# A change to a kernel

A Trainium2 kernel in raw Bass. Each change is traced through the code before it is run; then its result is given, and at the end why.

## The inputs

From the reference program:

~~~python
D_MODEL = 2048
BATCH = 1
SEQ = 256
DEPTH = 1
ATTN_WIDTH = D_MODEL // 2
ATTN_HEAD_DIM = 128
ATTN_HEADS = ATTN_WIDTH // ATTN_HEAD_DIM
DILATED_BRANCHES = ((128, 1), (512, 4), (2048, 16))
ROPE_THETA = 500000.0
ROPE_DIM = ATTN_HEAD_DIM // 4
HG_WIDTH = D_MODEL - ATTN_WIDTH
HG_EXPAND = 128
HG_HEADS = HG_WIDTH // HG_EXPAND
HG_CHUNK = 64
MIX_WIDTH = ATTN_WIDTH + HG_WIDTH
IN_COLS = 3 * ATTN_WIDTH + 4 * HG_WIDTH
D_FF = 4 * D_MODEL
N_MOD = 6
EPS = 1e-6
N_MIXERS = 3
SB_HEADS = 16
SB_HEAD_DIM = D_MODEL // SB_HEADS
SB_WIDTH = SB_HEADS * SB_HEAD_DIM
Q_BLOCK = 128
GM_CHUNK = 128
GM_GROUPS = 16
GM_WIDTH = D_MODEL
GM_GROUP_DIM = GM_WIDTH // GM_GROUPS
SSD_INNER = 2 * D_MODEL
SSD_HEAD_DIM = 64
SSD_HEADS = SSD_INNER // SSD_HEAD_DIM
SSD_GROUPS = 8
SSD_HPG = SSD_HEADS // SSD_GROUPS
SSD_STATE = 128
SSD_CONV = 4
SSD_CHUNK = 128
SSD_CONV_DIM = SSD_INNER + 2 * SSD_GROUPS * SSD_STATE
SSD_PROJ = SSD_INNER + SSD_CONV_DIM + SSD_HEADS
def setup_inputs(seed=0):
    out = dict(first_inputs(seed))
    for name, value in second_inputs(seed + 1).items():
        if name != "x":
            out[name + "_2"] = value
    return out
def setup_inputs(seed=0):
    import zlib
    import numpy as np
    out = dict(_drawn_inputs(seed))
    spreads = {}
    factors = {'norm1_w': 4.108,
     'q_norm_w': 8.0,
     'k_norm_w': 8.0,
     'attn_out_norm_w': 4.353,
     'hg_lb_logits': 6.899,
     'hg_norm_w': 6.569,
     'norm_mix_g_2': 4.396,
     'norm_mlp_g_2': 3.654,
     'sb_q_norm_g_2': 8.0,
     'sb_k_norm_g_2': 8.0}
    for name, (base, spread) in spreads.items():
        noise = np.random.default_rng([zlib.crc32(name.encode()), seed]).standard_normal(out[name].shape)
        drawn = base * np.exp(spread * noise) if base else spread * noise
        out[name] = __import__('jax').numpy.asarray(drawn.astype(out[name].dtype))
    for name, factor in factors.items():
        out[name] = (out[name] * factor).astype(out[name].dtype)
    return out
~~~

## The kernel

This version passes the check below. Parts that the changes do not touch are left out, as marked.

~~~python
from contextlib import ExitStack
import concourse.bass as bass
import numpy as np
from concourse import mybir
F32 = mybir.dt.float32
F32R = mybir.dt.float32r
I32 = mybir.dt.int32
U8 = mybir.dt.uint8
ALU = mybir.AluOpType
ACT = mybir.ActivationFunctionType
AX_X = mybir.AxisListType.X
P = 128
S, D = 256, 2048
T = S // P
KT = D // P
NC_ = 512
CH = 4
HD = 128
# ... lines 19 to 22 left out
EPS = 1e-6
HALF = HD // 8
# ... lines 25 to 30 left out
MLP0 = OUT0 + D // NC_
QKV0 = MLP0 + 2 * NU
WO0 = QKV0 + 3 * SB_GROUPS
MLP1 = WO0 + D // NC_
END = MLP1 + 2 * NU
RA = {"b_ada": (0, 96), "norm1": (96, 16), "norm2": (112, 16)}
RB = {"attn_out": (0, 8), "hgw": (8, 1), "lb": (9, 16), "nmix": (25, 16), "nmlp": (41, 16), "c": (57, 16)}
NRB = 73
SHIFT1, SCALE1, GATE1, SHIFT2, SCALE2, GATE2 = range(6)
ADA_BLOCKS = 4 * D // NC_
OUT_EARLY, WO_EARLY = 9, 9
ADA_EARLY = ADA_BLOCKS - D // NC_
ADA_SLOTS = 4 * ADA_EARLY
# ... lines 44 to 55 stand in the diff
    last = 2 * ADA_SLOTS
    return range(min(before(slot), last), min(before(slot + 1), last))
# ... lines 58 to 63 stand in the diff
ALL = tuple(range(KT // 2))
PIECES_BEFORE = {0: 0, 1: 4, 2: 6}
MIX_JOBS = 2 + HG_GROUPS + 2 * AT_GROUPS
POWER_OF = {0: 1, 1: 2 + 2 * AT_GROUPS, 2: MIX_JOBS + 1, 3: MIX_JOBS + 2, 5: MIX_JOBS + 3 + 2 * SB_GROUPS}
LEVELS = (1, 2, 4, 8, 16)
WIDTHS = (0, 1, 2, 4, 8, 16, 32, 64, 128)
NFINE = 1 + len(LEVELS)
NLV = len(WIDTHS)
MLP_LOOPS = ((0, 5), (5, 6), (6, NU // 2 - 1)), ((0, NU // 2 - 1),)
def build(nc, a, out):
    ctx = ExitStack()
    with ctx:
# ... lines 76 to 79 left out
        X = sb("X", [P, T, D])
# ... lines 81 to 84 left out
        ident, ones = sb("ident", [P, P]), sb("ones", [P, P])
        neg_s = sb("neg_s", [P, P])
        below, above = sb("below", [P, P]), sb("above", [P, P])
        count, maskadd = sb("count", [P, 3 * P]), sb("maskadd", [P, 3 * P])
        lv_mask = sb("lv_mask", [P, len(LEVELS), P], U8)
        wq_b, wk_b = sb("wq_b", [P, P]), sb("wk_b", [P, P])
        colA, colB = sb("colA", [P, P]), sb("colB", [P, NRB])
        mod = sb("mod", [P, 6, KT])
        g1, g2, gmix, zero_c, one_c = (sb(n, [P, KT]) for n in ("g1", "g2", "gmix", "zero_c", "one_c"))
        sc = sb("sc", [P, KT])
# ... lines 95 to 97 left out
        ssq, rstd, mhalf = sb("ssq", [P, 8]), sb("rstd", [P, 8]), sb("mhalf", [P, 8])
# ... lines 99 to 102 left out
        ada_part = sb("ada_part", [P, ADA_BLOCKS, NC_ // 32])
# ... lines 104 to 110 left out
        AM = sb("AM", [P, 3, GH, P], c=over)
# ... lines 112 to 114 left out
        MS = sb("MS", [P, 2, D], c=start)
        ada_raw = sb("ada_raw", [P, CH, D], c=start)
        turned = sb("turned", [P, 2, NC_], c=start)
# ... lines 118 to 124 left out
        Y0 = raw[:, 2:4, :, :].rearrange("p j k n -> p j (k n)")
        VN = V1[:, :, 0:NC_]
        V1_heads = V1[:, :, :].rearrange("p t (h e) -> p t h e", e=HD + 1)
        setup = MS[:, :, :].rearrange("p a n -> p (a n)")
        PS = ctx.enter_context(nc.psum_tensor("PS", [P, 8, NC_], F32))
        params_in, pos_in, bcast_in, x_in = sem("params_in"), sem("pos_in"), sem("bcast_in"), sem("x_in")
# ... lines 131 to 133 left out
        pool_const, dve_const, act_const, pe_const = (sem(n) for n in ("pool_const", "dve_const", "act_const", "pe_const"))
        ada_in = [sem(f"ada_in{j}") for j in range(CH)]
        ada_used, ada_pe, ada_sum, arg_rdy = sem("ada_used"), sem("ada_pe"), sem("ada_sum"), sem("arg_rdy")
# ... lines 137 to 139 left out
        ring_used, sel_rdy, mod_mm, mod_rdy = (sem(n) for n in ("ring_used", "sel_rdy", "mod_mm", "mod_rdy"))
        sum_rdy, rstd_rdy = sem("sum_rdy"), sem("rstd_rdy")
        y_rdy, x_done, row_rdy = sem("y_rdy"), sem("x_done"), sem("row_rdy")
        g_rdy, a_tr, a_hi, a_lo = sem("g_rdy"), sem("a_tr"), sem("a_hi"), sem("a_lo")
# ... lines 144 to 158 left out
        def bank(i, lo=0, hi=NC_):
            return PS[:, i, lo:hi]
# ... lines 161 to 167 left out
        def split_lo(dve, B, j):
            dve.wait_ge(hi_rdy, 4 * B + j + 1)
            dve.tensor_tensor(w_lo[:, j, :, :], raw[:, j, :, :], w_hi[:, j, :, :].bitcast(F32),
                              ALU.subtract).then_inc(lo_rdy, 1)
        def chunk(pe, B, j, pair, hi, lo, start, stop, half=None):
            pe.wait_ge(lo_rdy, 4 * B + j + 1)
            for t in range(T):
                for k in range(CH):
                    h, l = hi(k, t), lo(k, t)
                    first, last = start and k == 0, stop and k == CH - 1
                    pe.matmul(bank(pair + t), h, w_hi[:, j, k, :], start=first, stop=False)
                    pe.matmul(bank(pair + t), h, w_lo[:, j, k, :], start=False, stop=False)
                    mm = pe.matmul(bank(pair + t), l, w_hi[:, j, k, :], start=False, stop=last)
                if half is not None and t == 0:
                    mm.then_inc(half, 1)
            mm.then_inc(chunk_done, 1)
        def square_chunk(pe, B0, order, pos, take, half=None):
            b, k = order[pos]
            mine = [x for x, (b_, _) in enumerate(order) if b_ == b]
# ... lines 187 to 198 left out
        def a_chunk(pe, B, j, pair, turned=None):
            if turned is not None:
                pe.wait_ge(a_lo, KT // 2 * turned + 2 * (j + 1))
            chunk(pe, B, j, pair, lambda k, t: A_hi[:, CH * j + k, P * t:P * t + P],
                  lambda k, t: A_lo[:, CH * j + k, P * t:P * t + P], j == 0, j == CH - 1)
        def turn_pe(pe, n, src, steps=ALL, first=0, banks=WIDE):
            for pos, i in enumerate(steps):
                if n in PIECES_BEFORE and pos % 2 == 0 and n != 1:
                    pe.wait_ge(y_rdy, PIECES_BEFORE[n] + pos // 2 + 1)
                if pos >= len(banks):
                    pe.wait_ge(a_lo, KT // 2 * n + first + pos - len(banks) + 1)
                for q in range(4):
                    kt, t = 2 * i + q // 2, q % 2
                    mm = pe.transpose(bank(banks[pos % len(banks)], P * q, P * q + P), src[:, t, kt * P:kt * P + P], ident[:, :])
                mm.then_inc(a_tr, 1)
        def block_steps(b):
            return {"steps": (2 * b, 2 * b + 1), "first": 2 * b}
        def normalise(act, src, dst, c):
            for t in range(T):
                cols = slice(NC_ * c, NC_ * c + NC_)
                ins = act.activation(dst[:, t, cols], src[:, t, cols], ACT.Copy, scale=rstd[:, t:t + 1])
            ins.then_inc(y_rdy, 1)
        def columns(i, k):
            return slice(S * k, S * k + S), slice(2 * i + k, 2 * i + k + 1)
        def turn_act(act, n, g, s=None, tmp=None, steps=ALL, first=0, banks=WIDE, norm=None, between=None):
            if norm:
                act.wait_ge(rstd_rdy, POWER_OF[n])
                for c in (0, 1):
                    normalise(act, *norm, c)
            for pos, i in enumerate(steps):
# ... lines 229 to 234 stand in the diff
                for k in range(2):
                    c, kt = columns(i, k)
                    if s is None:
                        ins = act.activation(hi[:, c], src[:, c], ACT.Copy, scale=g[:, kt])
                    else:
                        act.activation(tmp[:, pos % 2, c], src[:, c], ACT.Identity, bias=s[:, kt], scale=g[:, kt])
                if s is not None:
                    act.drain()
                    ins = act.activation(hi, tmp[:, pos % 2, :], ACT.Copy)
                ins.then_inc(a_hi, 1)
                if between and pos in between:
                    between[pos]()
        def turn_dve(dve, n, g, s=None, tmp=None, steps=ALL, first=0, banks=WIDE, between=None):
            dve.drain()
            for pos, i in enumerate(steps):
                dve.wait_ge(a_hi, KT // 2 * n + first + pos + 1)
# ... lines 251 to 266 left out
        jobs = Jobs()
        def rsqrt(dve, w, mul, add, meanwhile=None):
            dve.drain()
            dve.tensor_scalar(ssq[:, 0:w], ssq[:, 0:w], mul, add, ALU.mult, ALU.add).then_inc(sum_rdy, 1)
            jobs.n += 1
            if meanwhile:
                meanwhile()
            dve.wait_ge(rstd_rdy, jobs.base + jobs.n)
        block = ctx.enter_context(nc.Block())
        @block.sync
        def _(sp):
            pa, pb = setup[:, 0:P], setup[:, P:2 * P]
            rows = [(pa, RA["b_ada"], a["b_ada"]), (pa, RA["norm1"], a["norm1_w"]), (pa, RA["norm2"], a["norm2_w"]),
                    (pb, RB["attn_out"], a["attn_out_norm_w"]), (pb, RB["hgw"], a["hg_norm_w"]),
                    (pb, RB["lb"], a["hg_lb_logits"]), (pb, RB["nmix"], a["norm_mix_g_2"]),
                    (pb, RB["nmlp"], a["norm_mlp_g_2"]), (pb, RB["c"], a["c"])]
            for tile, (r0, n), src in rows:
                sp.dma_start(tile[r0:r0 + n, :], src.rearrange("a (r p) -> (a r) p", p=P)).then_inc(params_in, 16)
# ... lines 285 to 291 stand in the diff
                if not isinstance(B, int) or B >= 1:
                    sp.wait_ge(lo_rdy, 4 * (B - 1) + j + 1)
                sp.dma_start(raw[:, j, :, :], src).then_inc(raw_in[j], 16)
            w_in = a["w_in"].rearrange("a (j k p) n -> p (a j) k n", j=CH, p=P)
            w_cols_at0 = proj_columns()
            def load_at0(n):
                b, k = AT0_ORDER[n]
                load(n // CH, n % CH, w_in[:, k, :, w_cols_at0[b]:w_cols_at0[b] + NC_])
# ... lines 300 to 313 stand in the diff
                            sp.dma_start(w_cols[:, i:i + 1], a[name].rearrange("a (p b) -> (a p) b", b=1)).then_inc(bcast_in, 16)
                    if (h, k) in LOADS_AFTER:
                        load_at0(LOADS_AFTER[h, k])
# ... lines 317 to 319 left out
            sp.wait_ge(a_tr, KT // 2)
            def ada_load(q):
                if q >= CH:
                    sp.wait_ge(ring_used, q - CH + 1)
                sp.dma_start(ada_ring[:, q % CH, :], ada_b[:, q % KT, D // NC_ + q // KT, :]).then_inc(ring_in[q % CH], 16)
# ... lines 325 to 333 left out
            def square(B0, w, order, ada):
                v = w.rearrange("a (j k p) (b n) -> p (a j) k b n", j=CH, p=P, n=NC_)
                for pos, (b, k) in enumerate(order):
# ... lines 337 to 341 left out
                    if ada and pos == 2 * CH - 1:
# ... lines 343 to 345 left out
                        sp.wait_ge(ring_used, 8 * ADA_EARLY)
                        sp.dma_start(X[:, :, :], a["x"].rearrange("a (t p) d -> p (a t) d", p=P)).then_inc(x_in, 16)
            def mlp(M, w1, w2, gates):
# ... lines 349 to 357 left out
                def gate_rows(k, half):
                    if not isinstance(k, int):
                        sp.wait_ge(gate_w_used, k - 1)
                    sp.dma_start(gate_w[:, half, :], ada_g[:, k, GATE2, :]).then_inc(gate_w_in[half], 16)
                up(M, 0)
                first = KT // 2 + 1 if gates else 0
                if gates:
# ... lines 365 to 375 left out
                    sp.wait_ge(gate_w_used, KT - 1)
                    sp.dma_start(gate_w[:, 0, :], a["b_ada"][0:1, GATE2 * D:(GATE2 + 1) * D].to_broadcast([P, D])).then_inc(gate_w_in[0], 16)
# ... lines 378 to 385 left out
            sp.dma_start(wq_b[:, 0:1], a["sb_q_norm_g_2"].rearrange("a (p b) -> (a p) b", b=1)).then_inc(sbw_in, 16)
            sp.dma_start(wk_b[:, 0:1], a["sb_k_norm_g_2"].rearrange("a (p b) -> (a p) b", b=1)).then_inc(sbw_in, 16)
# ... lines 388 to 393 left out
            for b in range(D // NC_):
                cols = slice(NC_ * b, NC_ * b + NC_)
                sp.wait_ge(acc_read, 4 * 2 * NU + 2 * 2 - 3 + b)
                sp.dma_start(out[:, :, cols].rearrange("a (t p) n -> p (a t) n", p=P), X[:, :, cols]).then_inc(stored, 16)
            sp.wait_ge(stored, 16 * D // NC_)
        ints = setup[:, 256:1024].bitcast(I32)
        dist, tmp_i = ints[:, 0:384], ints[:, 384:768]
        rows_i, cols_i, xor_i = (setup[:, c:c + P].bitcast(I32) for c in (1024, 1152, 1280))
        f_a, f_b = setup[:, 1408:1792], setup[:, 1792:2176]
        invf = setup[:, 2176:2176 + HALF]
        pos_i = rt[:, 0, 0:T].bitcast(I32)
        ang = setup[:, 2304:2304 + T * HALF].rearrange("p (t f) -> p t f", t=T)
        kk = setup[:, 2432:2432 + T * HALF].rearrange("p (t f) -> p t f", t=T)
        posf, lbt = setup[:, 2500:2502], setup[:, 2560:2584]
# ... lines 408 to 410 left out
        def _(pool):
# ... lines 412 to 434 left out
            def power(i):
                pool.wait_ge(sum_rdy, i + 1)
                pool.tensor_tensor(rstd[:, :], ssq[:, :], mhalf[:, :], ALU.pow).then_inc(rstd_rdy, 1)
# ... lines 438 to 445 left out
        def _(act):
            act.wait_ge(dve_const, 1)
            act.activation(sc[:, :], colB[:, RB["c"][0]:NRB], ACT.Sigmoid).then_inc(act_const, 1)
            act.wait_ge(dve_const, 2)
            act.activation(lbt[:, 0:16], lbt[:, 0:16], ACT.Exp).then_inc(act_const, 1)
            act.wait_ge(dve_const, 3)
            act.activation(sin[:, :, :], ang, ACT.Sin).then_inc(act_const, 1)
            act.activation(cos[:, :, :], ang, ACT.Sin, scale=0.5).then_inc(act_const, 1)
# ... lines 454 to 518 left out
            def norm_rows(n, which, dst):
                act.wait_ge(rstd_rdy, 2 + 2 * n + which)
# ... lines 521 to 556 left out
            def at_stage(n, B0, s, stick):
# ... lines 558 to 566 left out
                if not stick and s >= 4 and s % 2 == 0 and s <= 2 * GH + 2:
                    h = s // 2 - 2
                    act.wait_ge(rl_rdy, 4 * n + h + 1)
                    for t in range(T):
                        c0 = (HD + 1) * t
# ... lines 572 to 596 left out
                        act.activation(AMf[:, 0:384], bank(7, 0, 384), ACT.Copy).then_inc(pT_rdy, 1)
            act.wait_ge(rstd_rdy, POWER_OF[0])
            for c in range(4):
# ... lines 600 to 611 stand in the diff
            for i, (kind, idx, B0, nb) in enumerate(groups):
                for s in range(0 if i else HEAD, CH * nb):
                    if i:
                        pk, pi, pB, _ = groups[i - 1]
                        hg_stage(pi, pB, s) if pk == "hg" else at_stage(pi, pB, s, False)
# ... lines 617 to 620 left out
                    if kind == "hg" and idx == 0 and s == 15:
                        act.wait_ge(rstd_rdy, POWER_OF[1])
# ... lines 623 to 648 left out
            def mlp(m, M):
# ... lines 650 to 663 left out
                def turn(U, par):
                    act.wait_ge(h_tr, U + 1)
                    act.activation(H_hi[:, par, :, :].rearrange("p k s -> p (k s)"), PS[:, 6:8, :],
                                   ACT.Copy).then_inc(h_hi, 1)
                def down(B, U, par, end=False):
                    for j in range(CH):
                        if not end:
                            split_hi(act, B + 1, j)
                        if j == 1 and par is not None:
                            turn(U + 1, par)
                for j in range(CH):
                    split_hi(act, M + 1, j)
                if m:
                    act.wait_ge(rstd_rdy, POWER_OF[5])
                relu(M, NU * m, pairs[2])
                for j in range(CH):
                    split_hi(act, M + 2, j)
                    if j == 1:
                        turn(NU * m, 0)
                relu(M + 1, NU * m + 1, 0)
                down(M + 2, NU * m, 1)
                with act.Fori(0, NU // 2 - 1) as i:
# ... lines 686 to 692 stand in the diff
                split_hi(act, QKV0, j)
            for b in (0, 1):
                turn_act(act, 3, colB[:, RB["nmix"][0]:RB["nmix"][0] + KT], banks=(6, 7) if b else (0, 1), **block_steps(b))
            for b in (2, 3):
                split_hi(act, QKV0, b)
                turn_act(act, 3, colB[:, RB["nmix"][0]:RB["nmix"][0] + KT], banks=(6, 7) if b else (0, 1), **block_steps(b))
            def sb_group(g, first):
                B0 = QKV0 + 3 * g
                for s in range(12):
                    if not first:
# ... lines 703 to 709 left out
            turn_act(act, 4, one_c, steps=LATE4, first=len(EARLY4), banks=NARROW)
            for j in range(CH):
                split_hi(act, WO0 + 3, j)
            for b in range(4):
                split_hi(act, MLP1, b)
                turn_act(act, 5, colB[:, RB["nmlp"][0]:RB["nmlp"][0] + KT], banks=NARROW, **block_steps(b))
            mlp(1, MLP1)
# ... lines 717 to 727 stand in the diff
                    xs = X[:, t, NC_ * b:NC_ * (b + 1)]
                    d()
                    dve.tensor_tensor_reduce(rtf, xs, xs, 1.0, 0.0, ALU.mult, ALU.add, ssq_blocks[:, b, t:t + 1])
            def root_of_blocks():
                d()
                dve.tensor_reduce(ssq[:, 0:T], ssq_blocks[:, :, :].rearrange("p b t -> p t b"), AX_X, ALU.add)
                rsqrt(dve, T, 1.0 / D, EPS)
            dve.memset(ssq[:, :], 1.0)
            dve.wait_ge(pool_const, N_CONST)
            for mask, dst in ((3, f_a), (15, f_b)):
# ... lines 738 to 741 left out
            dve.scalar_tensor_tensor(out=f_a, in0=dist, scalar=float(S + P), in1=f_a, op0=ALU.is_le, op1=ALU.add)
            d()
            dve.tensor_tensor(f_a, f_a, f_b, ALU.add)
            d()
            dve.scalar_tensor_tensor(out=count[:, :], in0=dist, scalar=float(S), in1=f_a, op0=ALU.is_ge, op1=ALU.mult)
# ... lines 747 to 750 left out
            for c in (2, 3):
                dve.tensor_scalar(f_b, count[:, :], float(c), float(np.log(c)), ALU.is_equal, ALU.mult)
                d()
# ... lines 754 to 769 stand in the diff
            d()
            l0 = RB["lb"][0]
            dve.tensor_tensor(lbt[:, 16:24], colB[:, l0:l0 + 8], colB[:, l0 + 8:l0 + 16], ALU.max)
# ... lines 773 to 799 stand in the diff
                dve.tensor_copy(gmix[:, 0:8], colB[:, 0:8])
                dve.tensor_scalar(gmix[:, 8:16], one_c[:, 0:8], colB[:, 8:9], None, ALU.mult)
                dve.tensor_tensor(cos[:, :, :], cos[:, :, :], cos[:, :, :], ALU.mult)
# ... lines 803 to 811 left out
                for i, w in enumerate((wq_b, wk_b)):
                    for j, (z, h) in enumerate(((cos, 0), (sin, 1), (cos, 1), (sin, 0))):
                        dve.tensor_tensor(rope[:, i, j, :].rearrange("p (t f) -> p t f", t=T), z[:, :, :],
# ... lines 815 to 838 stand in the diff
                        ins = dve.tensor_scalar(MS[:, h, :], sl, sc[:, k:k + 1], None, ALU.mult)
                    else:
# ... lines 841 to 858 stand in the diff
                                  colA[:, KT * sec0:KT * sec1], ALU.add).then_inc(mod_rdy, 1)
            def scale(g_, sec, nm):
                r0 = RA[nm][0]
# ... lines 862 to 868 stand in the diff
                d()
                ins = dve.tensor_reduce(ada_part[:, n, :], rtf.rearrange("p (b c) -> p b c", c=32), AX_X, ALU.add)
                if n in (D // NC_ - 1, ADA_EARLY - 1):
                    ins.then_inc(parts_rdy, 1)
                d()
            def ada_sums(q):
                k, acc = q % KT, ada_acc[:, q // KT % 2, :, :].rearrange("p c n -> p (c n)")
                dve.wait_ge(ring_in[q % CH], 16 * (q // CH + 1))
                if k == 0:
                    ins = dve.tensor_scalar(acc, ada_ring[:, q % CH, :], sc[:, k:k + 1], None, ALU.mult)
# ... lines 879 to 973 left out
            def head_norm(n, which, tile, b, scale2, rotate, by_row, meanwhile):
                dve.wait_ge(sq_act, 2 * n + which + 1)
                dve.tensor_reduce(ssq[:, 0:8], wide(tile[:, :, :]), AX_X, ALU.add)
                if rotate:
                    d()
                    dve.tensor_scalar(ssq[:, 0:8], ssq[:, 0:8], scale2 / HD, scale2 * EPS, ALU.mult, ALU.add).then_inc(sum_rdy, 1)
# ... lines 980 to 1002 left out
            def at_stage(n, s, stick, col):
                d()
                if s >= 4 and s % 2 == 0 and s <= 2 * GH + 2:
# ... lines 1006 to 1009 left out
                    else:
# ... lines 1011 to 1013 left out
                        dve.reciprocal(rl[:, h % 2, :], sums).then_inc(rl_rdy, 1)
# ... lines 1015 to 1127 left out
            def mlp(m, M, total):
# ... lines 1129 to 1147 left out
                def turn(U, par):
                    dve.wait_ge(h_hi, U + 1)
                    flat = "p k s -> p (k s)"
                    dve.tensor_tensor(H_lo[:, par, :, :].rearrange(flat), PS[:, 6:8, :],
                                      H_hi[:, par, :, :].rearrange(flat).bitcast(F32), ALU.subtract).then_inc(h_lo, 1)
# ... lines 1153 to 1216 left out
            def mix_steps(b):
                turn_dve(dve, 3, colB[:, RB["nmix"][0]:RB["nmix"][0] + KT],
                         banks=(6, 7) if b else (0, 1), **block_steps(b))
            d()
            for b in range(4):
# ... lines 1222 to 1229 left out
                dve.tensor_tensor(X[:, :, cols], X[:, :, cols], (SQ, RE)[b % 2][:, :, :], ALU.add).then_inc(x_done, 1)
# ... lines 1231 to 1279 left out
            dve.memset(ssq[:, 0:1], 1.0).then_inc(acc_read, 2)
            mlp(1, MLP1, X)
            for b in range(4):
                cols, pb = slice(NC_ * b, NC_ * (b + 1)), pairs[1 + b % 2]
                dve.wait_ge(chunk_done, 4 * (END - 1) + b + 1)
                dve.tensor_tensor(X[:, :, cols], X[:, :, cols], PS[:, pb:pb + 2, :], ALU.add).then_inc(acc_read, 1)
        @block.tensor
        def _(pe):
# ... lines 1288 to 1291 left out
                used[p] = used[p] + 1
            pe.wait_ge(pool_const, N_CONST)
            pe.wait_ge(params_in, 16 * 9)
# ... lines 1295 to 1315 stand in the diff
                    rhs = ada_part[:, n0:n1, :].rearrange("p n (c r) -> p (n c) r", r=4)[:, :, r]
                    mm = pe.matmul(bank(b, 0, 4 * (n1 - n0)), Z[:, 96 - 32 * r:224 - 32 * r], rhs,
                                   start=r == 0, stop=r == 3)
                mm.then_inc(mod_mm, 1)
            def turn_group(src, first_bank):
                for i in range(2):
                    for q in range(4):
                        h, t = 2 * i + q // 2, q % 2
                        mm = pe.transpose(bank(first_bank + i, P * q, P * q + P), src[:, t, HD * h:HD * (h + 1)], ident[:, :])
                return mm
# ... lines 1326 to 1332 left out
            def hg_stage(g, s):
                if s < NLV:
# ... lines 1335 to 1342 left out
                    else:
# ... lines 1344 to 1346 left out
                        elif g:
                            pe.wait_ge(lv_cp, NFINE * g + l)
                        elif l > 1:
# ... lines 1350 to 1356 stand in the diff
                            mm = pe.matmul(bank(b, P * h, P * h + P), kT[:, h, 0:P], q_[:, h, P:S], start=True, stop=True)
                        else:
                            for t in range(T):
                                cols = slice(P * t, P * t + P)
                                mm = pe.matmul(bank(b + t, P * h, P * h + P), kT[:, h, cols], q_[:, h, cols], start=True, stop=True)
                    mm.then_inc(lv_mm, 1)
                if s == 10:
                    pe.wait_ge(lv_wide, (NLV - NFINE) * (g + 1))
                    pe.wait_ge(pair_read[0], AT_GROUPS + 3 * g + 2)
                    for h in range(GH):
                        cols = slice(HD * h, HD * (h + 1))
                        pe.matmul(bank(6, P * h, P * h + P), AM[:, 0, h, :], VN[:, 0, cols], start=True, stop=True)
                        pe.matmul(bank(7, P * h, P * h + P), AM[:, 2, h, :], VN[:, 0, cols], start=True, stop=False)
                        mm = pe.matmul(bank(7, P * h, P * h + P), AM[:, 1, h, :], VN[:, 1, cols], start=False, stop=True)
                    mm.then_inc(o_mm, 1)
# ... lines 1372 to 1381 left out
            def at_stage(n, s, stick):
                if s >= 1 and s % 2 == 1 and s <= 2 * GH - 1:
# ... lines 1384 to 1389 left out
                    if stick:
                        pe.matmul(bank(6, 0, S), kT[:, h, 0:P], qT[:, h, :], start=True, stop=True)
                        mm = pe.matmul(bank(6, S, S + P), kT[:, h, P:S], qT[:, h, P:S], start=True, stop=True)
                    else:
                        pe.matmul(bank(6, 0, P), qT[:, h, 0:P], kT[:, h, 0:P], start=True, stop=True)
                        mm = pe.matmul(bank(6, P, 3 * P), qT[:, h, P:S], kT[:, h, :], start=True, stop=True)
                    mm.then_inc(s_mm, 1)
                if s >= 2 and s % 2 == 0 and s <= 2 * GH:
# ... lines 1398 to 1401 left out
                    if stick:
                        L = E0f[:, 384:768]
# ... lines 1404 to 1406 left out
                        mm = pe.matmul(bank(7, S, S + P), below[:, :], L[:, S:S + P], start=True, stop=True)
                    else:
                        for i in range(3):
                            mm = pe.transpose(bank(7, P * i, P * i + P), E0f[:, 384 + P * i:512 + P * i], ident[:, :])
                    mm.then_inc(pT_mm, 1)
                if s >= 3 and s % 2 == 1 and s <= 2 * GH + 1:
                    h = (s - 3) // 2
                    cols = slice(HD * h, HD * (h + 1))
# ... lines 1415 to 1421 left out
                        pe.wait_ge(v_ones, 1)
                    pe.matmul(bank(7, 0, w), AMf[:, 0:P], v0, start=True, stop=True)
                    pe.matmul(bank(7, w, 2 * w), AMf[:, P:2 * P], v0, start=True, stop=False)
# ... lines 1425 to 1443 stand in the diff
                for s in range(0 if i else HEAD, CH * nb):
                    p = (s // CH) % 2 if kind == "hg" else s // CH
# ... lines 1446 to 1454 left out
                    if i:
                        pk, pi, pB, _ = groups[i - 1]
# ... lines 1457 to 1478 left out
            def tail(n, stick, turned, steps, B, order, early):
# ... lines 1480 to 1485 left out
                for s in range(2, 12):
                    if s - 2 < early:
                        pe.wait_ge(a_lo, KT // 2 * turned + min(len(steps), 2 * (s - 1)))
                        square_chunk(pe, B, order, s - 2, take)
                    at_stage(n, s, stick)
            def gate_spread(n, b, diag):
# ... lines 1492 to 1494 left out
                pe.matmul(bank(4 + b % 2), ones[:, :], diag, start=True, stop=True).then_inc(gate_mm, 1)
# ... lines 1496 to 1629 left out
~~~

## The check

Each version is built for the chip and then run in the instruction-level simulator with its race detector on. The run must end, and the outputs must be finite and agree with the reference within bounds. A version can fail by a data race, a semaphore race, a deadlock, NaN or inf, wrong values, a read of memory that it has not written, or a refusal by the build. The simulator fills memory that was never written with NaN and refuses most reads of bytes that still belong to an earlier tile. The race detector takes semaphore waits and drains, with what follows from them, as order. Queue order serves between TensorE's matmuls and transposes, except in the row-tile case below; on another engine it does not order a compute instruction's write after an earlier compute instruction's read, whatever the distance. It also counts as data races, when nothing orders them, two engines on one PSUM bank and 32-partition quadrant, reads included; two matmuls from different row tiles of one tiling mode into one bank and quadrant; and two Pool instructions in which different Q7 cores both read or both write the same 16 partitions, the cores being counted from each operand's start partition. A wait on an engine's compute instruction covers its earlier compute instructions. Most reads of SBUF or PSUM bytes last written under another tensor's name are refused, padding included.

## Change 1, to the kernel above

~~~diff
--- before.py
+++ after.py
@@ -44,12 +44,14 @@
 OUT_ORDER = WO_ORDER = [(b, k) for b in range(3) for k in (0, 1, 2)] + [(b, 3) for b in range(3)] + [(3, k) for k in range(4)]
 AT0_ORDER = [(b, k) for h in range(2) for b in range(3) for k in (2 * h, 2 * h + 1)]
 HEAD = CH * 3 // 2
-ADA_PE = 2
-ADA_DVE = KT - ADA_PE
+ADA_BY_PE = (1, 4, 7, 10, 13), (6,)
+PRE_COLS, SUM_COLS = (0, 96), (80, 112)
+def ada_share(h, k, mine):
+    return sum((b in ADA_BY_PE[a]) == mine for a in range(2) for b in range(KT) if (a, b) <= (h, k))
 LOADS_AFTER = {(0, 9): 0, (0, 11): 1, (0, 13): 2, (1, 0): 3, (1, 2): 4, (1, 4): 5, (1, 6): 6, (1, 9): 7}
-LOW_AFTER = {(0, 11): 0, (0, 13): 1, (1, 1): 2, (1, 3): 3, (1, 5): 4, (1, 7): 5, (1, 9): 6, (1, 11): 7}
+LOW_AFTER = {(0, 12): 0, (0, 14): 1, (1, 2): 2, (1, 4): 3, (1, 7): 4, (1, 9): 5, (1, 11): 6, (1, 13): 7}
 HG1_SLOT = CH * (OUT0 - 4)
-LEVEL_SLOTS = (range(HG1_SLOT, HG1_SLOT + 12),)
+LEVEL_SLOTS = (range(HG1_SLOT, HG1_SLOT + 7),)
 def ada_pieces(slot):
     def before(x):
         return max(0, 2 * (x - HEAD - 1)) - sum(v < x for r in LEVEL_SLOTS for v in r)
@@ -58,6 +60,7 @@
 def ada_collected(slot):
     return [n for q in ada_pieces(slot) if q % KT == KT - 1 for n in (2 * (q // KT), 2 * (q // KT) + 1)]
 FIRST, SECOND = (4, 5, 7, 2), (7, 6)
+SECOND_STEPS = (7, 7, 7, 6)
 WIDE, NARROW, TAIL, NEXT = (6, 7, 4, 5, 2, 3), (6, 7), (2, 3, 7, 4, 5), (6, 7, 2, 3, 0, 1)
 MIX_BANKS = ((4, 5), (6, 7), (4, 5), (6, 7))
 EARLY4, LATE4 = (0, 1, 2, 3, 4, 5), (6, 7)
@@ -229,6 +232,8 @@
                 if norm and pos in (2, 4) and 2 * len(steps) == KT:
                     normalise(act, *norm, pos // 2 + 1)
                 act.wait_ge(a_tr, KT // 2 * n + first + pos + 1)
+                if n == 0:
+                    act.wait_ge(g_rdy, i + 1)
                 src, hi = bank(banks[pos % len(banks)]), A_hi[:, 2 * i:2 * i + 2, :].rearrange("p k s -> p (k s)")
                 if s is not None and pos >= 2:
                     act.wait_ge(a_lo, KT // 2 * n + first + pos - 1)
@@ -285,7 +290,6 @@
             for t in range(T):
                 sp.dma_start(rt[:, 0, t:t + 1].bitcast(I32),
                              a["positions"][0:1, P * t:P * t + P].rearrange("a (p b) -> (a p) b", b=1)).then_inc(pos_in, 16)
-            sp.dma_start(X[:, :, :], a["x"].rearrange("a (t p) d -> p (a t) d", p=P)).then_inc(x_in, 16)
             def load(B, j, src):
                 if isinstance(B, int) and B == 0 and j == 2:
                     sp.wait_ge(y_rdy, 4)
@@ -300,14 +304,15 @@
             ada = a["w_ada"].rearrange("a (k p) (s n) -> p (a k) s n", p=P, n=D)
             for h in range(2):
                 for k in range(KT):
-                    r = KT * h + k - CH
-                    if r >= 0 and r % KT < ADA_DVE:
-                        sp.wait_ge(ada_used, ADA_DVE * (r // KT) + r % KT + 1)
-                    elif r >= 0:
-                        sp.wait_ge(ada_pe, ADA_PE * (r // KT) + r % KT - ADA_DVE + 1)
+                    h0, k0 = divmod(KT * h + k - CH, KT)
+                    if h0 >= 0 and k0 in ADA_BY_PE[h0]:
+                        sp.wait_ge(ada_pe, ada_share(h0, k0, True))
+                    elif h0 >= 0:
+                        sp.wait_ge(ada_used, ada_share(h0, k0, False))
                     sp.dma_start(ada_raw[:, k % CH, :].rearrange("p (s n) -> p s n", s=2),
                                  ada[:, k, 0:2, D // 2 * h:D // 2 * (h + 1)]).then_inc(ada_in[k % CH], 16)
                     if (h, k) == (0, CH - 1):
+                        sp.dma_start(X[:, :, :], a["x"].rearrange("a (t p) d -> p (a t) d", p=P)).then_inc(x_in, 16)
                         sp.dma_start(wq_b[:, :], a["q_norm_w"].to_broadcast([P, P])).then_inc(bcast_in, 16)
                         sp.dma_start(wk_b[:, :], a["k_norm_w"].to_broadcast([P, P])).then_inc(bcast_in, 16)
                         for i, name in enumerate(("q_norm_w", "k_norm_w")):
@@ -600,12 +605,10 @@
                 normalise(act, X, X, c)
             for n in (0, 1):
                 split_hi(act, 0, n)
-            act.wait_ge(g_rdy, 1)
             turn_act(act, 0, g1, mod[:, SHIFT1, :], turned, steps=ALL[:4], banks=FIRST)
             for n in range(2, CH * 2):
                 split_hi(act, n // CH, n % CH)
-            act.wait_ge(g_rdy, 2)
-            turn_act(act, 0, g1, mod[:, SHIFT1, :], turned, steps=ALL[4:], first=4, banks=SECOND,
+            turn_act(act, 0, g1, mod[:, SHIFT1, :], turned, steps=ALL[4:], first=4, banks=SECOND_STEPS,
                      between={1: lambda: split_hi(act, 2, 0)})
             split_hi(act, 2, 1)
             groups = proj_groups()
@@ -686,7 +689,7 @@
                     for e in range(2):
                         up(M + 3 + 4 * i + 2 * e, NU * m + 2 + 2 * i + e)
                         down(M + 4 + 4 * i + 2 * e, NU * m + 1 + 2 * i + e, e)
-            act.wait_ge(g_rdy, 3)
+            act.wait_ge(g_rdy, KT // 2 + 1)
             turn_act(act, 2, g2, mod[:, SHIFT2, :], SQ, banks=NEXT)
             mlp(0, MLP0)
             for j in (0, 1):
@@ -717,11 +720,6 @@
         @block.vector
         def _(dve):
             d = dve.drain
-            def root(junk):
-                for t in range(T):
-                    dve.tensor_tensor_reduce(junk[:, t, :], X[:, t, :], X[:, t, :], 1.0, 0.0, ALU.mult, ALU.add,
-                                             ssq[:, t:t + 1])
-                rsqrt(dve, T, 1.0 / D, EPS)
             rtf = rt[:, :, :].rearrange("p i n -> p (i n)")
             def block_squares(b):
                 for t in range(T):
@@ -754,16 +752,6 @@
                 dve.tensor_tensor(maskadd[:, :], maskadd[:, :], f_b, ALU.add)
                 d()
             dve.tensor_scalar(neg_s[:, :], above[:, :], -NEG, NEG, ALU.mult, ALU.add)
-            dve.tensor_tensor(xor_i, rows_i, cols_i, ALU.bitwise_xor)
-            d()
-            dve.scalar_tensor_tensor(out=f_a[:, 0:P], in0=xor_i, scalar=1.0, in1=above[:, :], op0=ALU.add, op1=ALU.mult)
-            d()
-            for i, w in enumerate(LEVELS):
-                dve.tensor_scalar(f_b[:, 0:P], f_a[:, 0:P], w + 1.0, None, ALU.is_ge)
-                d()
-                dve.scalar_tensor_tensor(out=lv_mask[:, i, :], in0=f_a[:, 0:P], scalar=2 * w + 1.0,
-                                         in1=f_b[:, 0:P], op0=ALU.is_lt, op1=ALU.mult)
-                d()
             dve.wait_ge(pe_const, 1)
             dve.tensor_copy(colA[:, :], bank(6, 0, P))
             dve.tensor_copy(colB[:, :], bank(6, P, P + NRB)).then_inc(dve_const, 1)
@@ -773,27 +761,45 @@
             d()
             dve.tensor_tensor(lbt[:, 0:8], colB[:, l0:l0 + 8], lbt[:, 16:24], ALU.subtract)
             dve.tensor_tensor(lbt[:, 8:16], colB[:, l0 + 8:l0 + 16], lbt[:, 16:24], ALU.subtract).then_inc(dve_const, 1)
-            dve.wait_ge(pos_in, 16 * T)
-            dve.tensor_copy(posf, pos_i)
+            dve.tensor_tensor(xor_i, rows_i, cols_i, ALU.bitwise_xor)
             d()
-            for t in range(T):
-                dve.tensor_scalar(ang[:, t, :], invf, posf[:, t:t + 1], None, ALU.mult)
+            dve.scalar_tensor_tensor(out=f_a[:, 0:P], in0=xor_i, scalar=1.0, in1=above[:, :], op0=ALU.add, op1=ALU.mult)
             d()
-            ROUND = 12582912.0
-            dve.tensor_scalar(kk, ang, float(1 / (2 * np.pi)), ROUND, ALU.mult, ALU.add)
-            d()
-            dve.tensor_scalar(kk, kk, ROUND, None, ALU.subtract)
-            d()
-            c1 = 6.28125
-            c2 = float(np.float32(np.round((2 * np.pi - c1) * 2 ** 21) / 2 ** 21))
-            for c in (c1, c2, float(2 * np.pi - c1 - c2)):
-                dve.scalar_tensor_tensor(out=ang, in0=kk, scalar=-c, in1=ang, op0=ALU.mult, op1=ALU.add)
-                d()
-            dve.tensor_scalar(ang, ang, 3.1415925, -3.1415925, ALU.min, ALU.max).then_inc(dve_const, 1)
+            for i, w in enumerate(LEVELS):
+                dve.tensor_scalar(f_b[:, 0:P], f_a[:, 0:P], w + 1.0, None, ALU.is_ge)
+                d()
+                dve.scalar_tensor_tensor(out=lv_mask[:, i, :], in0=f_a[:, 0:P], scalar=2 * w + 1.0,
+                                         in1=f_b[:, 0:P], op0=ALU.is_lt, op1=ALU.mult)
+                d()
             dve.wait_ge(act_const, 1)
             dve.tensor_tensor(sc[:, :], sc[:, :], colB[:, RB["c"][0]:NRB], ALU.mult)
-            dve.wait_ge(x_in, 16)
-            root(Y0)
+            d()
+            def angles():
+                dve.wait_ge(pos_in, 16 * T)
+                dve.tensor_copy(posf, pos_i)
+                d()
+                for t in range(T):
+                    dve.tensor_scalar(ang[:, t, :], invf, posf[:, t:t + 1], None, ALU.mult)
+                d()
+                ROUND = 12582912.0
+                dve.tensor_scalar(kk, ang, float(1 / (2 * np.pi)), ROUND, ALU.mult, ALU.add)
+                d()
+                dve.tensor_scalar(kk, kk, ROUND, None, ALU.subtract)
+                d()
+                c1 = 6.28125
+                c2 = float(np.float32(np.round((2 * np.pi - c1) * 2 ** 21) / 2 ** 21))
+                for c in (c1, c2, float(2 * np.pi - c1 - c2)):
+                    dve.scalar_tensor_tensor(out=ang, in0=kk, scalar=-c, in1=ang, op0=ALU.mult, op1=ALU.add)
+                    d()
+                dve.tensor_scalar(ang, ang, 3.1415925, -3.1415925, ALU.min, ALU.max).then_inc(dve_const, 1)
+            def first_root():
+                dve.wait_ge(x_in, 16)
+                for t in range(T):
+                    dve.tensor_tensor_reduce(Y0[:, t, :], X[:, t, :], X[:, t, :], 1.0, 0.0, ALU.mult, ALU.add,
+                                             ssq[:, t:t + 1])
+                d()
+                dve.tensor_scalar(ssq[:, 0:T], ssq[:, 0:T], 1.0 / D, EPS, ALU.mult, ALU.add).then_inc(sum_rdy, 1)
+                jobs.n += 1
             def bounds_and_angles():
                 dve.wait_ge(act_const, 4)
                 dve.tensor_tensor(lbt[:, 16:24], lbt[:, 0:8], lbt[:, 8:16], ALU.add)
@@ -815,24 +821,34 @@
                                           w[:, HALF * h:HALF * h + HALF].unsqueeze(1).to_broadcast([P, T, HALF]), ALU.mult)
                 dve.memset(w_cols[0:2 * HALF, :], 1.0).then_inc(w_rdy, 1)
                 d()
-            def half_modulation(h):
+            def direct_sums(h):
+                n = len(ADA_BY_PE[h])
                 kts = slice(KT // 2 * h, KT // 2 * (h + 1))
-                n = KT * (1 + ADA_PE)
-                dve.wait_ge(ada_sum, h + 1)
-                dve.wait_ge(ada_pe, ADA_PE * (h + 1))
-                dve.tensor_reduce(ada_part[:, 0, :], bank(6, n * h, n * h + n).rearrange("p (c m) -> p c m", m=1 + ADA_PE),
+                dve.wait_ge(ada_pe, ada_share(h, KT - 1, True))
+                dve.tensor_reduce(ada_part[:, 0, :], bank(6, PRE_COLS[h], PRE_COLS[h] + n * KT).rearrange("p (c m) -> p c m", m=n),
                                   AX_X, ALU.add)
                 d()
-                dve.tensor_tensor(mod[:, SHIFT1:GATE1, kts], ada_part[:, 0, :].rearrange("p (s k) -> p s k", s=2),
-                                  colA[:, 0:2 * KT].rearrange("p (s k) -> p s k", s=2)[:, :, kts], ALU.add).then_inc(mod_rdy, 1)
-                d()
-                r0 = RA["norm1"][0]
-                dve.scalar_tensor_tensor(out=g1[:, kts], in0=mod[:, SCALE1, kts], scalar=1.0,
-                                         in1=colA[:, r0 + kts.start:r0 + kts.stop], op0=ALU.add, op1=ALU.mult).then_inc(g_rdy, 1)
+                dve.tensor_tensor(ada_part[:, 1 + h, :].rearrange("p (s k) -> p s k", s=2),
+                                  ada_part[:, 0, :].rearrange("p (s k) -> p s k", s=2),
+                                  colA[:, 0:2 * KT].rearrange("p (s k) -> p s k", s=2)[:, :, kts], ALU.add)
+                d()
+            def step_modulation(i):
+                h, r0 = i // 4, RA["norm1"][0] + 2 * i
+                kts, two = slice(2 * i, 2 * i + 2), slice(2 * (i % 4), 2 * (i % 4) + 2)
+                dve.wait_ge(ada_sum, i + 1)
+                dve.tensor_tensor(mod[:, SHIFT1:GATE1, kts],
+                                  bank(6, SUM_COLS[h], SUM_COLS[h] + KT).rearrange("p (s k) -> p s k", s=2)[:, :, two],
+                                  ada_part[:, 1 + h, :].rearrange("p (s k) -> p s k", s=2)[:, :, two],
+                                  ALU.add).then_inc(mod_rdy, 1)
+                d()
+                dve.scalar_tensor_tensor(out=g1[:, kts], in0=mod[:, SCALE1, kts], scalar=1.0, in1=colA[:, r0:r0 + 2],
+                                         op0=ALU.add, op1=ALU.mult).then_inc(g_rdy, 1)
             def turn_first(steps, first, **more):
                 turn_dve(dve, 0, g1, mod[:, SHIFT1, :], turned, steps=steps, first=first, **more)
             for h in range(2):
-                for k in range(ADA_DVE):
+                for k in range(KT):
+                    if k in ADA_BY_PE[h]:
+                        continue
                     sl = ada_raw[:, k % CH, :]
                     dve.wait_ge(ada_in[k % CH], 16 * (h * (KT // CH) + k // CH + 1))
                     if k == 0:
@@ -841,18 +857,25 @@
                         ins = dve.scalar_tensor_tensor(out=MS[:, h, :], in0=sl, scalar=sc[:, k:k + 1],
                                                        in1=MS[:, h, :], op0=ALU.mult, op1=ALU.add)
                     ins.then_inc(ada_used, 1)
-                    if (h, k) == (0, 4):
+                    if (h, k) == (0, 0):
+                        angles()
+                    if (h, k) == (0, 3):
+                        first_root()
+                    if (h, k) == (0, 9):
+                        dve.wait_ge(rstd_rdy, 1)
                         bounds_and_angles()
-                    if (h, k) == (1, 0):
-                        half_modulation(0)
-                    if (h, k) == (1, 1):
+                    if k == 14:
+                        direct_sums(h)
+                    if h == 1 and k < 4:
+                        step_modulation(k)
+                    if h == 1 and k == 2:
                         turn_first(ALL[0:2], 0)
-                    if (h, k) == (1, 2):
+                    if h == 1 and k == 3:
                         turn_first(ALL[2:4], 2)
                     if (h, k) in LOW_AFTER:
                         n = LOW_AFTER[h, k]
                         split_lo(dve, n // CH, n % CH)
-                    dve.wait_ge(ada_used, ADA_DVE * h + k + 1)
+                    dve.wait_ge(ada_used, ada_share(h, k, False))
             def modulation(sec0, sec1, b=6):
                 n = KT * (sec1 - sec0)
                 dve.tensor_tensor(mod[:, sec0:sec1, :].rearrange("p s k -> p (s k)"), bank(b, 0, n),
@@ -862,7 +885,8 @@
                 d()
                 dve.scalar_tensor_tensor(out=g_[:, :], in0=mod[:, sec, :], scalar=1.0, in1=colA[:, r0:r0 + KT],
                                          op0=ALU.add, op1=ALU.mult).then_inc(g_rdy, 1)
-            half_modulation(1)
+            for i in range(4, KT // 2):
+                step_modulation(i)
             def ada_collect(n, acc):
                 d()
                 dve.transpose(rtf, acc)
@@ -1295,21 +1319,21 @@
             pe.transpose(bank(6, 0, P), setup[:, 0:P], ident[:, :])
             pe.transpose(bank(6, P, P + NRB), setup[0:NRB, P:2 * P], ident[0:NRB, 0:NRB]).then_inc(pe_const, 1)
             pe.wait_ge(dve_const, 1)
-            def half_sums(h, m, column):
+            def piece_sums(h, k):
+                n, m = len(ADA_BY_PE[h]), ADA_BY_PE[h].index(k)
+                pe.wait_ge(ada_in[k % CH], 16 * (h * (KT // CH) + k // CH + 1))
                 for c in range(KT):
-                    at = (1 + ADA_PE) * (KT * h + c) + m
-                    lhs, rhs = column(c)
-                    mm = pe.matmul(bank(6, at, at + 1), lhs, rhs, start=True, stop=True)
-                return mm
-            def piece_sums(h, m):
-                k = ADA_DVE + m
-                pe.wait_ge(ada_in[k % CH], 16 * (h * (KT // CH) + k // CH + 1))
-                half_sums(h, 1 + m, lambda c: (ada_raw[:, k % CH, P * c:P * c + P], sc[:, k:k + 1])).then_inc(ada_pe, 1)
-            def sums(h):
-                piece_sums(h, 0)
-                pe.wait_ge(ada_used, ADA_DVE * (h + 1))
-                half_sums(h, 0, lambda c: (MS[:, h, P * c:P * c + P], ones[:, 0:1])).then_inc(ada_sum, 1)
-                piece_sums(h, 1)
+                    at = PRE_COLS[h] + n * c + m
+                    mm = pe.matmul(bank(6, at, at + 1), ada_raw[:, k % CH, P * c:P * c + P], sc[:, k:k + 1], start=True, stop=True)
+                mm.then_inc(ada_pe, 1)
+            def step_sums(i):
+                h = i // 4
+                if i % 4 == 0:
+                    pe.wait_ge(ada_used, ada_share(h, KT - 1, False))
+                for c in (2 * (i % 4), 2 * (i % 4) + 1, KT // 2 + 2 * (i % 4), KT // 2 + 2 * (i % 4) + 1):
+                    at = SUM_COLS[h] + c
+                    mm = pe.matmul(bank(6, at, at + 1), MS[:, h, P * c:P * c + P], ones[:, 0:1], start=True, stop=True)
+                mm.then_inc(ada_sum, 1)
             def mod_columns(n0, n1, Z, b=6):
                 pe.wait_ge(sel_rdy, 1)
                 for r in range(4):
@@ -1350,7 +1374,7 @@
                             pe.wait_ge(lv_cp, l - 1)
                         else:
                             pe.wait_ge(pair_read[2], AT_GROUPS)
-                            pe.wait_ge(mod_rdy, 3)
+                            pe.wait_ge(mod_rdy, KT // 2 + 1)
                     q_ = bT if l else qT
                     for h in range(GH):
                         if WIDTHS[l] == P:
@@ -1425,19 +1449,27 @@
                     pe.matmul(bank(7, w, 2 * w), AMf[:, 2 * P:3 * P], v1, start=False, stop=True).then_inc(pv_mm, 1)
             def turn(n, src, **parts):
                 turn_pe(pe, n, src, **parts)
+            pe.wait_ge(ada_used, 1)
+            for k in ADA_BY_PE[0]:
+                piece_sums(0, k)
             turn(0, X, steps=ALL[:4], banks=FIRST)
-            pe.wait_ge(ada_used, 1)
-            sums(0)
+            for i in range(4):
+                step_sums(i)
             for n in range(HEAD):
                 at0_chunk(pe, n)
+                if n == 2:
+                    piece_sums(1, ADA_BY_PE[1][0])
             pe.wait_ge(y_rdy, 4)
             turn(0, X, steps=ALL[4:5], first=4, banks=SECOND)
-            sums(1)
-            pe.wait_ge(mod_rdy, 2)
-            turn(0, X, steps=ALL[5:6], first=5, banks=SECOND[1:])
-            for i, b in ((6, 7), (7, 6)):
-                pe.wait_ge(a_hi, i - 1)
-                turn(0, X, steps=ALL[i:i + 1], first=i, banks=(b,))
+            for i in range(4, 7):
+                step_sums(i)
+            pe.wait_ge(a_hi, 5)
+            turn(0, X, steps=ALL[5:6], first=5, banks=SECOND)
+            step_sums(7)
+            pe.wait_ge(a_hi, 6)
+            turn(0, X, steps=ALL[6:7], first=6, banks=SECOND)
+            pe.wait_ge(mod_rdy, KT // 2)
+            turn(0, X, steps=ALL[7:], first=7, banks=SECOND[1:])
             groups = proj_groups()
             for i, (kind, idx, B0, nb) in enumerate(groups):
                 prev_used = list(used)
~~~

### Trace

1. The hunks, in order.
 - Constants: `ADA_BY_PE` gives PE pieces 1, 4, 7, 10, 13 of half 0 and piece 6 of half 1. `PRE_COLS`, `SUM_COLS`, `ada_share`, `LOW_AFTER`, `LEVEL_SLOTS` and `SECOND_STEPS` are new or altered.
 - `turn_act`: for n == 0 a wait `g_rdy, i + 1` per step.
 - SP: the x load moves behind ada piece (0, 3); the `ada_raw` slot waits use `ada_share`.
 - ACT: the two whole-half `g_rdy` waits go; the second turn uses `SECOND_STEPS`; the later wait becomes `KT // 2 + 1`.
 - DVE: `root` goes; the level masks move; `angles`, `first_root`, `direct_sums` and `step_modulation` replace the inline code and `half_modulation`; the loop gets new positions.
 - PE: `piece_sums` and `step_sums` use bank 6; the turn order changes; the `mod_rdy` wait becomes 9.

2. Slot reuse of `ada_raw`. Load (0, 5) replaces (0, 1), a PE piece, and waits `ada_pe` for `ada_share(0, 1, True)` = 1. Load (0, 4) replaces (0, 0) and waits `ada_used` 1. Load (1, 0) replaces (0, 12); the DVE pieces up to 12 are 0, 2, 3, 5, 6, 8, 9, 11, 12, so it waits 9. Load (1, 10) replaces (1, 6) and waits `ada_pe` 6. Half 0 has 11 DVE pieces, half 1 has 15. The counts match the increments.

3. Does moving the x load starve the start? `first_root` runs at (0, 3) and waits `x_in, 16`. SP issues X directly after load (0, 3), and loads 0 to 3 have no slot wait. The sum increments `sum_rdy`, Pool's `power` raises `rstd_rdy`, and ACT normalises X in four pieces to `y_rdy` 4. SP's `load_at0(2)`, after (0, 13), needs `y_rdy` 4, and that chain needs nothing from PE after its setup transposes (`pe_const`). It is met.

4. Is the setup storage still intact? `setup` is `MS` flattened; `MS[:, 0, :]` is columns 0 to 2047. The masks use `xor_i`, `f_a` and `f_b` before piece (0, 0), with drains between. `angles` runs after (0, 0) but uses columns 2176 to 2502, which lie in `MS[:, 1, :]`. That half is first written at (1, 0), while `bounds_and_angles` waits `act_const, 4` at (0, 9). The `d()` after the `sc` product orders `sc` before piece (0, 0), and PE's `ada_used, 1` covers it for `piece_sums`. These bytes are in order.

5. Bank 6 columns. Half 0's direct sums take 5 * 16 = 80 columns, 0 to 79; step sums take 80 to 95; half 1's direct sums take 96 to 111 and its step sums 112 to 127. They are disjoint. `direct_sums(0)` at k = 14 waits `ada_pe` 5, and PE's next write of bank 6 waits `ada_used` 11, given at k = 15 after the drained read. That read is separated.

6. Are the step sums separated from the step reads? `step_sums(0)` to `step_sums(3)` run on PE with only the first waiting; each ends in `.then_inc(ada_sum, 1)`. DVE's `step_modulation(0)` waits only `ada_sum, i + 1` = 1 and reads bank 6, while steps 1 to 3 may still be writing it. The Trainium skill's page on PSUM says that two engines on one bank and quadrant collide even at disjoint columns. Nothing printed gives the missing order. In time, DVE first runs piece (1, 0) over 2048 columns after releasing PE at k = 15, so the sixteen one-column matmuls can well be over. Steps 4 to 6 have the same shape with no such gap. This is a possible bank race, whose report at steps 0 to 3 depends on how the detector carries `ada_sum`.

7. First turn, ACT side. After the four normalises ACT does `split_hi` for j = 0 and 1, so `hi_rdy` is 2. The body of `split_hi` is left out; that it supplies `hi_rdy` follows from `split_lo`'s wait and every printed call being on `act`. Then `turn_act(act, 0, g1, ..., steps=ALL[:4], banks=FIRST)` runs in full before `for n in range(2, CH * 2)`. So the third `hi_rdy` comes only after all four turn steps. PE's four transposes use four banks with no reuse wait, so `a_tr` reaches 4 before the step sums.

8. Now `g_rdy`. Steps i = 0, 1, 2, 3 wait for 1, 2, 3, 4. The increments come from `step_modulation(i)`, called by `if h == 1 and k < 4: step_modulation(k)`. Hence `g_rdy` is 1 after (1, 0), 2 after (1, 1), 3 during (1, 2), and 4 only at (1, 3).

9. DVE at the pieces in question. `split_lo` at (0, 12) and (0, 14) needs `hi_rdy` 1 and 2, which ACT gives. At (1, 0) and (1, 1) the step modulations run. At (1, 2) the order is the ada product, `step_modulation(2)`, `turn_first(ALL[0:2], 0)`, then the `LOW_AFTER` test. The two turn steps wait `a_hi` 1 and 2, which ACT supplies because `g_rdy` is already 3, and they raise `a_lo` to 2. Up to here everything moves.

10. Is the next wait on DVE met? `LOW_AFTER` has `(1, 2): 2`, so `split_lo(dve, 0, 2)` runs and executes `dve.wait_ge(hi_rdy, 4 * B + j + 1)`, that is 3. ACT meanwhile finishes step 2 (`g_rdy` 3, `a_lo` 1) and reaches step 3: its `a_lo` wait of 2 is met, but `g_rdy, i + 1` asks for 4. That increment is in `step_modulation(3)` at (1, 3), behind DVE's blocked wait. ACT's third `split_hi` is behind its own blocked wait. The cycle is DVE waiting for `hi_rdy` 3, and ACT waiting for `g_rdy` 4.

11. Can another source break the cycle? `g_rdy` also rises in `scale(...)`, but that runs on DVE after the loop. All printed `split_hi` calls take `act`, and block 0, j = 2 is in the loop after the turn. Piece k = 2 of half 1 is not in `ADA_BY_PE[1]`, so DVE does not skip it. Before the change, ACT waited once for `g_rdy` 1, given at (1, 0), so four steps needed only `a_lo` 2 from (1, 1), and `split_lo` after that could be met. The per-step wait made the difference; the cycle holds on every schedule.

12. Remaining places. `SECOND_STEPS` (7, 7, 7, 6) matches PE's banks for steps 4 to 7: 7, 7, 7 and `SECOND[1:]` = 6. Steps 5 and 6 wait `a_hi` 5 and 6 only, while DVE also reads bank 7 for the low part in `turn_dve`; whether a wait covers that is not settled by the printed lines, and the run does not get there. `g_rdy` and `mod_rdy` of `KT // 2 + 1` = 9 equal eight steps plus the next modulation.

13. Weighing. The step 10 cycle is certain and comes at piece (1, 2). The step 6 bank race is possible and, where it bears on steps 0 to 3, earlier, but its overlap is not certain; the overlap at steps 4 to 6 lies beyond the hang. The forecast is a deadlock between DVE and ACT, with the bank race as the alternative.

Verdict before the run: it deadlocks (chance of passing: 3 in 100).

### Result

The version failed with a data race.

~~~text
PsumBankConflict: PSUM bank conflict (core 0): DVE READ(PS) and the earlier PE WRITE(PS) both use PSUM bank 6, partitions 0-31, and nothing orders them: the earlier instruction is PE instruction #111 and engine DVE is only synchronized with PE instructions through #102.
Prior Instruction I-4708 :  PE Matmult out=[dt.float32@PS_set+3158:[[4096, 128], [1, 1]]] in=[dt.float32@ones_set:[[128, 128], [1, 1]], dt.float32@MS_set+768:[[4096, 128], [1, 128]]] start_tensor_calc=True stop_tensor_calc=True tile_size=(128, 128) tile_position=(0, 0) 
Current Instruction I-2532 : DVE TensorTensor wait:S[ada_sum]>=1 out=[dt.float32@mod_set:[[96, 128], [16, 2], [1, 2]]] in=[dt.float32@PS_set+3152:[[4096, 128], [8, 2], [1, 2]], dt.float32@ada_part_set+16:[[256, 128], [8, 2], [1, 2]]] op=AluOpType.add  update:S[mod_rdy]++1
~~~

## Trying a fix

Step 6 found it: `ada_sum >= 1` covers PE only through #102, the end of `step_sums(0)`; #111, column 86, opens `step_sums(3)`. Steps 4 to 7 share the slip. Each half needs its writes before its reads. Step 10's deadlock also needs `split_lo` 2 moved to (1, 3).

~~~diff
--- before.py
+++ after.py
@@ -50,5 +50,5 @@
     return sum((b in ADA_BY_PE[a]) == mine for a in range(2) for b in range(KT) if (a, b) <= (h, k))
 LOADS_AFTER = {(0, 9): 0, (0, 11): 1, (0, 13): 2, (1, 0): 3, (1, 2): 4, (1, 4): 5, (1, 6): 6, (1, 9): 7}
-LOW_AFTER = {(0, 12): 0, (0, 14): 1, (1, 2): 2, (1, 4): 3, (1, 7): 4, (1, 9): 5, (1, 11): 6, (1, 13): 7}
+LOW_AFTER = {(0, 12): 0, (0, 14): 1, (1, 3): 2, (1, 4): 3, (1, 7): 4, (1, 9): 5, (1, 11): 6, (1, 13): 7}
 HG1_SLOT = CH * (OUT0 - 4)
 LEVEL_SLOTS = (range(HG1_SLOT, HG1_SLOT + 7),)
@@ -836,5 +836,5 @@
                 h, r0 = i // 4, RA["norm1"][0] + 2 * i
                 kts, two = slice(2 * i, 2 * i + 2), slice(2 * (i % 4), 2 * (i % 4) + 2)
-                dve.wait_ge(ada_sum, i + 1)
+                dve.wait_ge(ada_sum, 4 * (h + 1))
                 dve.tensor_tensor(mod[:, SHIFT1:GATE1, kts],
                                   bank(6, SUM_COLS[h], SUM_COLS[h] + KT).rearrange("p (s k) -> p s k", s=2)[:, :, two],
@@ -1462,9 +1462,8 @@
             pe.wait_ge(y_rdy, 4)
             turn(0, X, steps=ALL[4:5], first=4, banks=SECOND)
-            for i in range(4, 7):
+            for i in range(4, 8):
                 step_sums(i)
             pe.wait_ge(a_hi, 5)
             turn(0, X, steps=ALL[5:6], first=5, banks=SECOND)
-            step_sums(7)
             pe.wait_ge(a_hi, 6)
             turn(0, X, steps=ALL[6:7], first=6, banks=SECOND)
~~~

`step_modulation` reads bank 6 only after all four sums of a half, and `step_sums(7)` no longer follows a wait that depends on step 4's read. The counts 4 and 8 are reached without DVE's reads. At (1, 3) `g_rdy` is 4 and ACT can go on to the third `split_hi`. The remaining risk lies in left-out bodies and in the new `LEVEL_SLOTS`, whose later ada pieces the first fault may have hidden. Chance of passing: 77 in 100.

The patched version passed the check.

The run confirms that the patched version passes; it was not run on a chip. It cures the bank race and gives up part of the stepping: each half's first step read waits for all four sums. Moving `split_lo` 2 to (1, 3) was not tested alone. "The counts 4 and 8 are reached without DVE's reads" is too wide: neither needs the step reads of its own half, but the `ada_used` waits of 11 and 26 put them after `direct_sums(0)` and `direct_sums(1)`, and the second also puts 8 after half 0's step reads. `piece_sums(1, 6)` writes bank 6 too, between the chunks; its order after half 0's step reads rests on `at0_chunk`, whose body is left out.

## Why change 1 failed

The check's rule decides: two engines on one bank and 32-partition quadrant need an order, whatever the columns.

Before the change, `half_modulation(h)` waited both `ada_sum` at h + 1 and `ada_pe` at `ADA_PE * (h + 1)`. The second wait covered `piece_sums(h, 1)`, the last write that PE made to bank 6 for that half.

A chip can be harmed: the PSUM page of the Trainium skill has colliding accesses raise `PSUM_COLLISION` and corrupt reads. The exact overlap on silicon was not run.

The trace in hindsight. Step 6 had the pair, and quoted `.then_inc(ada_sum, 1)`. It then let timing soften it: "the sixteen one-column matmuls can well be over". Step 13 ranked a certain unordered pair as possible. The stated detector counts order from waits, so timing was no defence, and the read at (1, 0) precedes the stall at (1, 2).

The timing was also unchecked. The Trainium skill gives about 1227 ns for a 2048-element fp32 SBUF `tensor_scalar` and about 107 ns per 128-column weight load, so sixteen loads alone may outlast that piece.

Step 12 also says that DVE reads bank 7 in the second turn. The body of `turn_dve` that would show it is left out. The patched version keeps the `a_hi` 5 and 6 waits as the only guard before bank 7 is written again, and it passed, so DVE makes no such unordered read there.

The cycle of steps 8 to 11 follows from the printed waits, with the one assumption about `split_hi` that step 7 names, but no run showed it. The patched version lacks it: `split_lo` 2 now comes at (1, 3), after `step_modulation(3)` has raised `g_rdy` to 4.

To carry over. When one batch of PSUM sums is split into steps with a semaphore count each, check whether the producer goes on writing the same bank and quadrant after the count the reader waits for, with no wait that puts those writes after the read. Under this check, disjoint columns or a likely gap in time do not order the pair.
